# A change to a kernel

A Trainium2 kernel in Tile for eight cores. Each change is traced through the code before it is run; then its result is given, and at the end why.

## The inputs

From the reference program:

~~~python
D_MODEL = 1024
BATCH = 1
SEQ = 512
DEPTH = 1
N_HEADS = 8
HEAD_DIM = 64
ATTN_WIDTH = N_HEADS * HEAD_DIM
Q_BLOCK = 128
CONV_WIDTH = D_MODEL // 2
CONV_KERNEL = 31
N_EXPERTS = 32
TOP_K = 4
D_EXPERT = D_MODEL
SWIGLU_LIMIT = 7.0
SWIGLU_ALPHA = 1.702
MOE_BLOCK = 128
RMS_EPS = 1e-5
LN_EPS = 1e-5
N_MOD = 6
COL_SIZES = (CONV_WIDTH, CONV_WIDTH,
             ATTN_WIDTH, ATTN_WIDTH, ATTN_WIDTH,
             N_HEADS,
             D_MODEL, D_MODEL)
IN_COLS = sum(COL_SIZES)
kernel_name = "hybrid_conv_fox_moe_block"
_drawn_inputs = setup_float32
def setup_float32(seed: int = 0) -> dict:
    key = jax.random.key(0)
    ks = jax.random.split(key, 24)
    f32 = jnp.float32
    L, D = DEPTH, D_MODEL
    def nrm(k, shape, fan_in, mult=1.0):
        return jax.random.normal(k, shape, f32) * (mult * fan_in ** -0.5)
    return {
        "x": jax.random.normal(ks[0], (BATCH, SEQ, D), f32),
        "c": jax.random.normal(ks[1], (BATCH, D), f32),
        "w_ada": nrm(ks[2], (L, D, N_MOD * D), D, 0.5),
        "b_ada": 0.02 * jax.random.normal(ks[3], (L, N_MOD * D), f32),
        "norm1_g": 1.0 + 0.05 * jax.random.normal(ks[4], (L, D), f32),
        "w_in": nrm(ks[5], (L, D, IN_COLS), D),
        "b_forget": jax.random.uniform(ks[6], (L, N_HEADS), f32, 1.0, 4.0),
        "conv_w": nrm(ks[7], (L, CONV_KERNEL, CONV_WIDTH), CONV_KERNEL),
        "conv_b": 0.02 * jax.random.normal(ks[8], (L, CONV_WIDTH), f32),
        "conv_ln_g": 1.0 + 0.05 * jax.random.normal(ks[9], (L, CONV_WIDTH), f32),
        "conv_ln_b": 0.02 * jax.random.normal(ks[10], (L, CONV_WIDTH), f32),
        "w_conv_out": nrm(ks[11], (L, CONV_WIDTH, D), CONV_WIDTH),
        "w_attn_out": nrm(ks[12], (L, ATTN_WIDTH, D), ATTN_WIDTH),
        "w_out": nrm(ks[13], (L, D, D), D),
        "norm2_g": 1.0 + 0.05 * jax.random.normal(ks[14], (L, D), f32),
        "w_router": nrm(ks[15], (L, D, N_EXPERTS), D),
        "b_router": 0.01 * jax.random.normal(ks[16], (L, N_EXPERTS), f32),
        "w_exp_in": nrm(ks[17], (L, N_EXPERTS, D, 2 * D_EXPERT), D),
        "b_exp_in": 0.02 * jax.random.normal(ks[18], (L, N_EXPERTS, 2 * D_EXPERT), f32),
        "w_exp_out": nrm(ks[19], (L, N_EXPERTS, D_EXPERT, D), D_EXPERT),
        "b_exp_out": 0.02 * jax.random.normal(ks[20], (L, N_EXPERTS, D), f32),
        "final_g": 1.0 + 0.05 * jax.random.normal(ks[21], (D,), f32),
    }
def setup_float32(seed=0):
    import zlib
    import numpy as np
    out = dict(_drawn_inputs(seed))
    spreads = {}
    factors = {'norm1_g': 4.135,
     'conv_b': 6.753,
     'conv_ln_g': 5.32,
     'conv_ln_b': 23.459,
     'b_router': 14.196,
     'b_exp_in': 8.0,
     'b_exp_out': 24.911,
     'norm2_g': 3.296}
    for name, (base, spread) in spreads.items():
        noise = np.random.default_rng([zlib.crc32(name.encode()), seed]).standard_normal(out[name].shape)
        drawn = base * np.exp(spread * noise) if base else spread * noise
        out[name] = __import__('jax').numpy.asarray(drawn.astype(out[name].dtype))
    for name, factor in factors.items():
        out[name] = (out[name] * factor).astype(out[name].dtype)
    return out
def setup_inputs():
    return {k: jnp.asarray(v).astype(jnp.bfloat16) for k, v in setup_float32(0).items()}
~~~

## The kernel

This version passes the check below. Parts that the changes do not touch are left out, as marked.

~~~python
import ml_dtypes
import numpy as np
import concourse.bass as bass
from concourse import mybir
BF = mybir.dt.bfloat16
F32 = mybir.dt.float32
AF = mybir.ActivationFunctionType
OP = mybir.AluOpType
AX = mybir.AxisListType
GROUPS = [list(range(8))]
AXES = ("core_a", "core_b", "hbm")
P = 128
DBG = None
WARM1 = 6
SMAX = float(1.0 / (1.0 + np.exp(-1.702 * 7.0)))
def input_shard_spec():
    return {
        "w_ada": (None, None, AXES),
        "b_ada": (None, AXES),
        "b_forget": (None, AXES),
        "conv_w": (None, None, AXES),
        "conv_b": (None, AXES),
        "w_exp_in": (None, AXES, None, None),
        "b_exp_in": (None, AXES, None),
        "w_exp_out": (None, AXES, None, None),
    }
def _constants():
    i = np.arange(P)
    ident = np.eye(P)
    neg = np.where(i[None, :] > i[:, None], -1e30, 0.0)
    tri = (i[:, None] <= i[None, :]).astype(np.float32)
    ones = np.ones((P, P))
    iota = np.broadcast_to((i + 1.0)[None, :], (P, P))
    ident2 = (i[:, None] % 64 == np.arange(64)[None, :]).astype(np.float32)
    sel = (16 * np.arange(4)[None, :, None] + (i % 16)[:, None, None] == np.arange(64)[None, None, :]).reshape(P, 256)
    return np.concatenate([ident, neg, tri, ones, iota, ident2, sel], 1).astype(ml_dtypes.bfloat16)
def kernel(tc, ins, outs):
    nc = tc.nc
    dbg = DBG or (lambda *a: None)
    V, A, T, G, Y = nc.vector, nc.scalar, nc.tensor, nc.gpsimd, nc.sync
    cdram = nc.inline_tensor(_constants(), "kconst")
# ... lines 42 to 44 left out
    with ExitStack() as st:
        cp = st.enter_context(tc.tile_pool(name="const", bufs=1))
        dp = st.enter_context(tc.tile_pool(name="dram", bufs=1, space=bass.MemoryType.DRAM))
        ps1 = ExitStack()
        ps = ps1.enter_context(tc.tile_pool(name="ps", bufs=8, space=bass.MemoryType.PSUM))
        sched = st.enter_context(tc.manual_schedule())
        wp = st.enter_context(tc.tile_pool(name="wexp", bufs=14))
        stage = ExitStack()
        p1 = stage.enter_context(tc.tile_pool(name="p1", bufs=1))
        def bank(dt=F32):
            return ps.tile([P, 512] if dt == F32 else [P, 1024], dt, tag="b", name="b")
        def chunk(name, dt=BF):
            return wp.tile([P, 4096] if dt == BF else [P, 2048], dt, tag="w", name=name)
        def after(dma, *insts):
            for i in insts:
                tc.add_manual_dep(dma.ins, i.ins.name, mybir.DependencyInfo(mybir.DependencyClass.Sync, mybir.DependencyReason.DATA), reason="queue pacing")
            return dma
        A.preload_act_table_set("natural_log_exp_and_others")
        mTt = cp.tile([P, 8, 6], F32, name="mT")
        rcc = p1.tile([P, 4, 64], BF, name="rcc")
        rca = p1.tile([P, 4, 64], BF, name="rca")
        rg = p1.tile([P, 8, 2, 64], BF, name="rg")
        hall = cp.tile([P, 4, 1024], BF, name="hall")
        gl = cp.tile([P, 4, 4], F32, name="gl")
        ex1 = ExitStack()
        cc = ex1.enter_context(tc.collective(replica_groups=GROUPS, shared_outs=[mTt[:], rcc[:], rca[:], rg[:], hall[:], gl[:]], sems=6))
        def send(i, dst, src, **k):
            inc = cc.remote_dma_broadcast_einops(dst, src, remote_sem=cc.sems[i], **k)
            return lambda: cc.wait_inc(cc.sems[i], inc, acquire=[dst])
        c8 = cp.tile([P, 8], BF, name="c8")
        A.dma_start(out=c8[:], in_=ins["c"][0].rearrange("(k p) -> p k", p=P))
        bada = cp.tile([P, 6], BF, name="bada")
        A.dma_start(out=bada[:], in_=ins["b_ada"][0].rearrange("(k p) -> p k", p=P))
        wada = []
        for h in range(2):
            t = chunk("wada")[:, 0:3072].rearrange("p (k f) -> p k f", k=4)
            Y.dma_start(out=t, in_=ins["w_ada"][0, 512 * h:512 * (h + 1), :].rearrange("(k p) f -> p k f", p=P))
            wada.append(t)
        kc = cp.tile([P, 960], BF, name="kc")
        A.dma_start(out=kc[:], in_=cdram[:, :])
        ident, neg, tri, ones, iota = (kc[:, 128 * j:128 * (j + 1)] for j in range(5))
        ident2 = kc[:, 640:704]
        sel64 = kc[:, 704:960].rearrange("p (q f) -> p q f", q=4)
        xt = chunk("xt").rearrange("p (t d) -> p t d", t=4)
        xr = ins["x"][0].rearrange("(t p) d -> p t d", p=P)
        for t in range(4):
            Y.dma_start(out=xt[:, t], in_=xr[:, t])
        ones32 = cp.tile([P, P], F32, name="ones32")
        G.memset(ones32[:], 1.0)
        vecs = cp.tile([16, P], BF, name="vecs")
        G.dma_start(out=vecs[0:8], in_=ins["norm1_g"][:, :].rearrange("o (k p) -> (o k) p", p=P))
        G.dma_start(out=vecs[8:16], in_=ins["norm2_g"][:, :].rearrange("o (k p) -> (o k) p", p=P))
        cb = p1.tile([P, 1], BF, name="cb")
        for o in range(2):
            G.dma_start(out=cb[64 * o:64 * o + 64], in_=ins["conv_b"][:, :].rearrange("o p -> p o"))
        bfg = p1.tile([P, 1], BF, name="bfg")
        G.dma_start(out=bfg[:], in_=ins["b_forget"][:, :].to_broadcast([P, 1]))
        lnv = p1.tile([8, P], BF, name="lnv")
        G.dma_start(out=lnv[0:4].rearrange("q (r p) -> q r p", p=16), in_=ins["conv_ln_g"][0].rearrange("(r q p) -> q r p", q=4, p=16))
        G.dma_start(out=lnv[4:8].rearrange("q (r p) -> q r p", p=16), in_=ins["conv_ln_b"][0].rearrange("(r q p) -> q r p", q=4, p=16))
        cwv = p1.tile([16, P], BF, name="cwv")
        G.memset(cwv[:], 0.0)
        cwr = ins["conv_w"][0]
        G.dma_start(out=cwv[0:16, 0:64], in_=cwr[0:31:2, :])
        G.dma_start(out=cwv[0:15, 64:128], in_=cwr[1:31:2, :])
        ck = chunk("wz")
        cs_ = chunk("ws")
        cg = chunk("wg")
        kf = lambda t, o, n: t[:, o:o + 8 * n].rearrange("p (k f) -> p k f", k=8)
        wzq, wzu, wzv, wzg0 = kf(ck, 0, P), kf(ck, 1024, P), kf(ck, 2048, 65), kf(ck, 2568, P)
        wsq, wsl, wsu, wzg1 = kf(cs_, 0, P), kf(cs_, 1024, P), kf(cs_, 2048, P), kf(cs_, 3072, P)
        wsv, wsg0, wsg1 = kf(cg, 0, 65), kf(cg, 520, P), kf(cg, 1544, P)
        win = ins["w_in"][0].rearrange("(k p) f -> p k f", p=P)
        win_dmas = []
        for t, dst, src, n in ((wzq, 0, 1024, 64), (wzq, 64, 1536, 64), (wzv, 64, 2560, 1), (wzv, 0, 2048, 64), (wzu, 64, 512, 64), (wzu, 0, 0, 64),
                               (wzg0, 0, 2568, 128), (wzg1, 0, 3592, 128)):
            win_dmas.append(Y.dma_start(out=t[:, :, dst:dst + n], in_=win[:, :, bass.ds(pid * n + src, n)]))
        w1t, w2t, exp_d = [], [], []
        for e in range(4):
            w1 = ins["w_exp_in"][0, e].rearrange("(k p) f -> p k f", p=P)
            w2 = ins["w_exp_out"][0, e].rearrange("(k p) f -> p k f", p=P)
            pieces = {}
            for h in range(2):
                for g in range(2):
                    t = chunk("w1").rearrange("p (k f) -> p k f", k=8)
                    c0 = g * 1024 + h * 512
                    exp_d.append((Y, t, w1[:, :, c0:c0 + 512]))
                    pieces[h, g] = t
            w1t.append(pieces)
            l2 = []
            for h in range(2):
                t = chunk("w2").rearrange("p (k f) -> p k f", k=4)
                exp_d.append((Y, t, w2[:, 4 * h:4 * h + 4, :]))
                l2.append(t)
            w2t.append(l2)
        exp_i = iter(exp_d)
        def load(n, *gate):
            for _ in range(n):
                _y, t, src = next(exp_i)
                d = Y.dma_start(out=t, in_=src)
                if gate:
                    after(d, *gate)
        vh = p1.tile([P, 4, P], BF, name="vh")
        G.memset(vh[:], 1.0)
        vl = p1.tile([P, 4, P], BF, name="vl")
        G.memset(vl[:], 0.0)
        apad = p1.tile([P, 272], BF, name="apad")
        G.memset(apad[:], 0.0)
        ec = cp.tile([P, 8], F32, name="ec")
        A.activation(ec[:], c8[:], AF.Exp, scale=-1.0)
        V.tensor_scalar(ec[:], ec[:], 1.0, None, OP.add)
        V.reciprocal(ec[:], ec[:])
        V.tensor_tensor(ec[:], ec[:], c8[:], OP.mult)
        sT = cp.tile([P, 8, 2], BF, name="sT")
# ... lines 159 to 166 left out
        m6 = cp.tile([P, 6], F32, name="m6")
        V.tensor_reduce(m6[:], pm[:, 0:24].rearrange("p (h j t) -> p j h t", h=2, t=2), AX.XY, OP.add)
        im6 = V.tensor_add(m6[:], m6[:], bada[:])
        after(win_dmas[0], im6)
# ... lines 171 to 173 left out
        i32 = cp.tile([P, P], F32, name="i32")
        V.tensor_copy(i32[:], ident)
        def warm(n):
            b = bank()
            for _ in range(n):
                T.matmul(b[:], ident, kc[:, 0:512], start=True, stop=True)
        xT = chunk("xT").rearrange("p (k f) -> p k f", k=8)
        ss = p1.tile([P, 4], F32, name="ss")
        junkA = p1.tile([P, 1024], BF, name="junkA", tag="t1")
        junkV = p1.tile([P, 1024], BF, name="junkV", tag="t2")
        for t in range(4):
# ... lines 185 to 188 left out
            if t < 3:
                (A.copy if t == 1 else V.tensor_copy)(xT[:, :, 128 * t:128 * (t + 1)], tb)
            else:
                V.tensor_copy(xT[:, 0:4, 128 * t:128 * (t + 1)], tb[:, 0:4])
                A.copy(xT[:, 4:8, 128 * t:128 * (t + 1)], tb[:, 4:8])
            if t == 0:
                A.activation(junkA[:], xt[:, t], AF.Square, accum_out=ss[:, t:t + 1])
# ... lines 196 to 200 left out
        vT = cp.tile([P, 40], F32, name="vT")
# ... lines 202 to 207 left out
        mrow = p1.tile([8, 2, P], F32, name="mrow")
        mdram = dp.tile([8, 2, P], F32, name="mdram")
        sh2r = p1.tile([64, 8, P], F32, name="sh2r", tag="t6")
        g2b = cp.tile([P, 8, P], F32, name="g2b")
        cwS = cp.tile([P, 16], F32, name="cwS")
# ... lines 213 to 216 left out
        a1 = cp.tile([P, 8], F32, name="a1")
        V.scalar_tensor_tensor(a1[:], sc1, 1.0, vT[:, 0:8], OP.add, OP.mult)
        a2 = cp.tile([P, 8], F32, name="a2")
        shb = cp.tile([P, 8], BF, name="shb")
        shw = p1.tile([P, 8, P], BF, name="shw", tag="t3")
        A.copy(shb[:], sh1)
        for k in range(8):
            V.tensor_scalar(wsq[:, k], wzq[:, k], a1[:, k:k + 1], None, OP.mult)
        A.copy(mrow[:].rearrange("p j f -> p (j f)"), b[0:8, 0:256])
        Y.dma_start(out=mdram[:], in_=mrow[:])
        def branch_weights(name):
            t = chunk(name).rearrange("p (q d) -> p q d", q=4)
            d = []
            for q in range(4):
                d.append(Y.dma_start(out=t[:, q], in_=ins[name][0].rearrange("(r q p) d -> q r p d", q=4, p=16)[q]))
            return t, d
        wcv, wcv_d = branch_weights("w_conv_out")
        wat, wat_d = branch_weights("w_attn_out")
        Y.dma_start(out=sh2r[:], in_=mdram[:, 0].unsqueeze(0).to_broadcast([64, 8, P]))
        Y.dma_start(out=g2b[:], in_=mdram[:, 1].unsqueeze(0).to_broadcast([P, 8, P]))
        wo, wo_d = [], []
        for h in range(2):
            t = chunk("wo").rearrange("p (k d) -> p k d", k=4)
            wo_d.append(Y.dma_start(out=t, in_=ins["w_out"][0, 512 * h:512 * (h + 1)].rearrange("(k p) d -> p k d", p=P)))
            wo.append(t)
        sh2r = sh2r[:].rearrange("p k f -> p (k f)")
        g2b = g2b[:].rearrange("p k f -> p (k f)")
        for k in range(8):
            A.activation(wsv[:, k], wzv[:, k], AF.Copy, scale=a1[:, k:k + 1])
        A.activation(junkA[:], xt[:, 3], AF.Square, accum_out=ss[:, 3:4])
        A.copy(shw[:], sh1.unsqueeze(2).to_broadcast([P, 8, P]))
        for k in range(8):
            V.scalar_tensor_tensor(wsl[:, k], wzq[:, k], a1[:, k:k + 1], wsq[:, k], OP.mult, OP.subtract)
        V.scalar_tensor_tensor(junkV[:], xt[:, 2], 1.0, xt[:, 2], OP.mult, OP.mult, accum_out=ss[:, 2:3])
        V.tensor_scalar(ss[:], ss[:], 1.0 / 1024, 1e-5, OP.mult, OP.add)
        A.activation(ss[:], ss[:], AF.Ln)
        rs1 = p1.tile([P, 4], F32, name="rs1")
        A.activation(rs1[:], ss[:], AF.Exp, scale=-0.5)
        dgr = p1.tile([P, 4, P], F32, name="dgr", tag="dgr", bufs=2)
        for t in range(4):
            V.tensor_scalar(dgr[:, t], i32[:], rs1[:, t:t + 1], None, OP.mult)
        for k in range(8):
            A.activation(wsu[:, k], wzu[:, k], AF.Copy, scale=a1[:, k:k + 1])
        G.tensor_scalar(a2[:], sc2, 1.0, None, OP.add)
        G.tensor_tensor(a2[:], a2[:], vT[:, 8:16], OP.mult)
        wd = p1.tile([P, 16, P], BF, name="wd")
        for o, cw in ((0, cwT), (64, cwS[:])):
            G.tensor_tensor(wd[:, :, o:o + 64], ident2.unsqueeze(1).to_broadcast([P, 16, 64]), cw.unsqueeze(2).to_broadcast([P, 16, 64]), OP.mult)
        cbf = p1.tile([P, 1], F32, name="cbf")
        G.tensor_copy(cbf[:], cb[:])
        b1 = cp.tile([P, 2048], BF, name="b1")
        G.memset(b1[:], 0.0)
        tri32 = cp.tile([P, P], F32, name="tri32")
        G.tensor_copy(tri32[:], tri)
        brb = p1.tile([64, 32], BF, name="brb")
        G.dma_start(out=brb[:], in_=ins["b_router"][:, :].to_broadcast([64, 32]))
        wr = p1.tile([P, 8, 32], BF, name="wr")
        G.dma_start(out=wr[:], in_=ins["w_router"][0].rearrange("(k p) f -> p k f", p=P))
        b2 = p1.tile([32, 1024], BF, name="b2")
        G.dma_start(out=b2[:], in_=ins["b_exp_out"][0])
        fgb = cp.tile([64, 1024], BF, name="fgb")
        G.dma_start(out=fgb[:], in_=ins["final_g"][:].unsqueeze(0).to_broadcast([64, 1024]))
        for e in range(4):
            G.dma_start(out=b1[32 * e:32 * e + 1], in_=ins["b_exp_in"][0, e:e + 1, :])
        rowsel = cp.tile([P, 4, P], BF, name="rowsel")
        for e in range(4):
            G.tensor_copy(rowsel[:, e], ident[:, 32 * e:32 * e + 1].to_broadcast([P, P]))
        zb = cp.tile([P, 4], F32, name="zb")
        nzb = cp.tile([P, 4], F32, name="nzb")
        def zmm(b, w, start, stop):
            for k in range(8):
                T.matmul(b[:], w[:, k], xT[:, k], start=(start and k == 0), stop=(stop and k == 7))
        def zbias(wr_):
            b = bank()
            for k in range(8):
                T.matmul(b[:, 0:1], wr_[:, k], shb[:, k:k + 1], start=(k == 0), stop=(k == 7))
            return b
        bq = bank()
        zmm(bq, wsq, True, False)
        b0 = zbias(wzq)
        pv = bank()
        for t in range(4):
            for k in range(8):
                T.matmul(pv[:, 65 * t:65 * t + 65], xT[:, k, 128 * t:128 * (t + 1)], wsv[:, k], start=(k == 0), stop=(k == 7))
        zmm(bq, wsl, False, True)
        pvb = bank()
        for k in range(8):
# ... lines 304 to 306 left out
        rsb = p1.tile([P, 512], F32, name="rsb")
# ... lines 308 to 310 left out
        vb = p1.tile([P, 65], F32, name="vb")
# ... lines 312 to 314 left out
        vf = p1.tile([P, 4, 65], F32, name="vf")
        for t in range(4):
            V.scalar_tensor_tensor(vf[:, t], pv[:, 65 * t:65 * t + 65], rs1[:, t:t + 1], vb[:], OP.mult, OP.add)
        fa = p1.tile([P, 4], F32, name="fa")
        fl = p1.tile([P, 4], F32, name="fl")
# ... lines 320 to 323 left out
        tq = p1.tile([P, 512], F32, name="zt", tag="zt", bufs=3)
        HI = p1.tile([P, 512], BF, name="HI")
        LO = p1.tile([P, 512], BF, name="LO")
        qk1 = p1.tile([P, 1024], BF, name="qk1", tag="t3")
        qk2 = p1.tile([67, 1024], BF, name="qk2", tag="t1")
        QS, KS = qk1[:, 0:512], qk1[:, 512:1024]
        QH, KL = qk2[:, 0:512], qk2[:, 512:1024]
# ... lines 331 to 335 left out
        ls = p1.tile([P, 4], F32, name="ls")
# ... lines 337 to 344 left out
        nf = p1.tile([P, 4], F32, name="nf")
        nf3 = p1.tile([P, 4, 3], BF, name="nf3")
        rem = p1.tile([P, 4], F32, name="rem")
# ... lines 348 to 353 left out
        tu = p1.tile([P, 512], F32, name="zt", tag="zt", bufs=3)
# ... lines 355 to 367 left out
        sg = p1.tile([P, 512], F32, name="sg", tag="t4")
# ... lines 369 to 388 left out
        nm = p1.tile([P, 4], F32, name="nm")
        for i in range(4):
# ... lines 391 to 393 left out
            pe = p1.tile([P, 512], BF, name=f"pe{i}", tag=f"pe{i}")
# ... lines 395 to 399 left out
        sndc = p1.tile([64, 8, 64], BF, name="sndc")
        snda = p1.tile([64, 8, 64], BF, name="snda")
# ... lines 402 to 404 left out
        for i in range(4):
# ... lines 406 to 409 left out
            ptb = p1.tile([P, 512], BF, name=f"ptb{i}", tag=f"ptb{i}")
            V.tensor_copy(ptb[:, 0:n], pt[:, 0:n])
            ptbs.append(ptb)
        sgt = p1.tile([P, 8, 2, 64], BF, name="sgt")
        def gate_in(w, bz, bg):
            V.tensor_scalar(nzb[:, 2 + w:3 + w], bz[:, 0:1], -1.0, None, OP.mult)
            tg = p1.tile([P, 512], F32, name="zt", tag="zt", bufs=3)
            V.tensor_tensor(tg[:], bg[:], rsb[:], OP.mult)
            return tg
        def gate_act(w, tg):
            A.activation(tg[:], tg[:], AF.Exp, scale=-1.0, bias=nzb[:, 2 + w:3 + w])
            A.activation(tg[:], tg[:], AF.Ln, bias=1.0)
            return A.activation(sgt[:, :, w, :], tg[:].rearrange("p (s f) -> p s f", s=8), AF.Exp, scale=-1.0)
# ... lines 423 to 430 left out
        rcp = p1.tile([64, 512], F32, name="rcp", tag="t5")
# ... lines 432 to 449 left out
        mu = p1.tile([P, 64], F32, name="mu")
        V.tensor_scalar(mu[:], pmu[:, 0:64], 1.0 / 512, None, OP.mult)
        cen = p1.tile([P, 4, 64], F32, name="cen", tag="ptb0")
        V.tensor_tensor(cen[:], rcc[:], mu[:].unsqueeze(1).to_broadcast([P, 4, 64]), OP.subtract)
        sq = p1.tile([P, 4, 64], BF, name="sq")
# ... lines 455 to 464 left out
        rl = p1.tile([P, 64], F32, name="rl")
        V.tensor_scalar(rl[:], pvr[:, 0:64], 1.0 / 512, 1e-5, OP.mult, OP.add)
        A.activation(rl[:], rl[:], AF.Ln)
        A.activation(rl[:], rl[:], AF.Exp, scale=-0.5)
        tg1 = gate_in(1, b3_, bg1)
        V.tensor_tensor(cen[:], cen[:], rl[:].unsqueeze(1).to_broadcast([P, 4, 64]), OP.mult)
        V.tensor_tensor(cen[:], cen[:], lnT[:, 4:8].unsqueeze(2).to_broadcast([P, 4, 64]), OP.add)
        isg = gate_act(1, tg1)
        wgt = send(3, rg[:], sgt[:], rearrange="R p S g f -> S p R g f")
        load(3, isg)
        wgt()
        el = p1.tile([P, 4, 64], F32, name="el", tag="ptb1")
# ... lines 477 to 479 left out
        act = p1.tile([P, 4, 64], BF, name="act")
# ... lines 481 to 485 left out
        wr32 = p1.tile([P, 8, 32], F32, name="wr32")
        G.tensor_copy(wr32[:], wr[:])
        wra = p1.tile([P, 8, 32], F32, name="wra")
        G.tensor_tensor(wra[:], wr32[:], a2[:].unsqueeze(2).to_broadcast([P, 8, 32]), OP.mult)
        shr = p1.tile([P, 8, 64], F32, name="shr", tag="dgr", bufs=2)
        G.tensor_copy(shr[:], sh2.unsqueeze(2).to_broadcast([P, 8, 64]))
        xoT = p1.tile([P, 8, 64], F32, name="xoT")
# ... lines 493 to 500 left out
        m1 = p1.tile([P, 8, 64], F32, name="m1", tag="t1")
        m2 = p1.tile([P, 8, 64], F32, name="m2", tag="t2")
        mix = p1.tile([P, 8, 64], BF, name="mix", tag="pe0")
# ... lines 504 to 507 left out
        lb = p1.tile([64, 32], F32, name="lb")
        V.tensor_add(lb[:], plb[0:64, 0:32], brb[:])
        warm(3)
        x2 = p1.tile([P, 8, 64], F32, name="x2", tag="t4")
        ub = p1.tile([P, 8, 64], BF, name="ub", tag="pe1")
        sq2 = p1.tile([P, 8, 64], BF, name="sq2", tag="pe2")
        for h in range(4):
# ... lines 515 to 518 left out
            for d in (2 * h, 2 * h + 1):
                pd = px[:, 64 * d - 128 * h:64 * (d + 1) - 128 * h]
                V.scalar_tensor_tensor(x2[:, d], pd, g1[:, d:d + 1], xoT[:, d], OP.mult, OP.add)
                A.activation(ub[:, d], x2[:, d], AF.Copy, scale=a2[:, d:d + 1])
            V.tensor_tensor(sq2[:, 2 * h:2 * h + 2], x2[:, 2 * h:2 * h + 2], x2[:, 2 * h:2 * h + 2], OP.mult)
# ... lines 524 to 529 left out
        r2 = p1.tile([64, 1], F32, name="r2")
        V.tensor_scalar(r2[:], pr[0:64, 0:1], 1.0 / 1024, 1e-5, OP.mult, OP.add)
        A.activation(r2[:], r2[:], AF.Ln)
        A.activation(r2[:], r2[:], AF.Exp, scale=-0.5)
        h2s = p1.tile([64, 1024], BF, name="h2s")
        ih2 = V.scalar_tensor_tensor(h2s[:], put[0:64, :], r2[:], sh2r, OP.mult, OP.add)
        wh = send(4, hall[:], h2s[:], repeat="R (q p) f -> S (R p) q f", sizes={"q": 4})
        pl = bank()
        for k in range(8):
            T.matmul(pl[0:64, 0:32], x2[:, k, :], wra[:, k, :], start=(k == 0), stop=(k == 7))
        lg = p1.tile([64, 32], F32, name="lg")
        V.scalar_tensor_tensor(lg[:], pl[0:64, 0:32], r2[:], lb[:], OP.mult, OP.add)
        m8 = p1.tile([64, 8], F32, name="m8")
        V.max(m8[:], lg[:])
        nmx = p1.tile([64, 1], F32, name="nmx")
        V.tensor_scalar(nmx[:], m8[:, 0:1], -1.0, None, OP.mult)
        eg = p1.tile([64, 32], F32, name="egt")
        A.activation(eg[:], lg[:], AF.Exp, bias=nmx[:])
        A.preload_act_table_set("sigmoid_and_others")
        gs = p1.tile([64, 1], F32, name="gs")
        V.scalar_tensor_tensor(eg[:], lg[:], m8[:, 3:4], eg[:], OP.is_ge, OP.mult, accum_out=gs[:])
        V.reciprocal(gs[:], gs[:])
        gate = cp.tile([64, 32], F32, name="gate")
# ... lines 553 to 560 left out
        x2t = cp.tile([64, 1024], F32, name="x2t")
        x2hl = cp.tile([64, 2, 1024], BF, name="x2hl")
        b = bank()
        T.transpose(b[0:32, 0:64], gate[:], i32[0:64, 0:64])
        gT = p1.tile([32, 64], BF, name="gT")
        V.tensor_copy(gT[:], b[0:32, 0:64])
        for h in range(2):
            c = slice(512 * h, 512 * (h + 1))
            b = bank()
            T.matmul(b[0:64, :], gT[:], b2[:, c], start=True, stop=True)
            V.tensor_tensor(x2t[:, c], b[0:64, :], g2b[0:64, c], OP.mult)
            b = bank()
            for k in range(4):
# ... lines 574 to 577 left out
        ph = st.enter_context(tc.tile_pool(name="ph", bufs=1, space=bass.MemoryType.PSUM, reuse_waits="tile"))
        ps = st.enter_context(tc.tile_pool(name="ps2", bufs=2, space=bass.MemoryType.PSUM, reuse_waits="tile"))
        held = []
        for i in range(6):
            b = ph.tile([P, 512], F32, name=f"held{i}")
            T.matmul(b[:], ident, kc[:, 0:512], start=True, stop=True)
            held.append(b)
        mp = st.enter_context(tc.tile_pool(name="moe", bufs=1, reuse_waits="tile"))
        ind = mp.tile([P, 16], BF, name="ind")
        V.tensor_scalar(ind[:], gl[:].rearrange("p q e -> p (q e)"), 0.0, None, OP.is_gt)
        pp = bank()
        T.matmul(pp[:, 0:16], tri, ind[:], start=True, stop=False)
        for t in range(1, 4):
            T.matmul(pp[:, 4 * t:16], ones, ind[:, 0:16 - 4 * t], start=False, stop=(t == 3))
        pk = bank()
        for t in range(4):
            T.matmul(pk[:, 0:4], ones, ind[:, 4 * t:4 * t + 4], start=(t == 0), stop=(t == 3))
        cnt = mp.tile([1, 8], mybir.dt.int32, name="cnt")
        V.tensor_scalar(cnt[0:1, 0:4], pk[0:1, 0:4], 1.0, 128.0, OP.max, OP.min)
        pos = mp.tile([P, 4, 4], F32, name="pos")
        V.tensor_tensor(pos[:].rearrange("p q e -> p (q e)"), pp[:, 0:16], ind[:], OP.mult)
        dbg("pos", pos)
        ybs, sts, xgs, sgs = [], [], [], []
        ysum = mp.tile([P, 4, 1024], BF, name="ysum")
        rcq = [mp.tile([P, 4, 512], BF, name=f"rcq{c}") for c in range(2)]
        oall = [mp.tile([P, 4, 512], BF, name=f"oall{c}") for c in range(2)]
        cc = st.enter_context(tc.collective(replica_groups=GROUPS, shared_outs=[t[:] for t in rcq + oall], sems=4))
        def shapes():
            for e in range(4):
                n = nc.values_load(cnt[0:1, e:e + 1], engines=[mybir.EngineType.PE], min_val=1, max_val=128)
                T.move_shape([T.shape_register(e)], [[(1, n)]])
        def dyn(ap, e):
            return ap.shape_from_register(T.shape_register(e))
        def gather(e):
            cut = (lambda a: dyn(a, e)) if e else (lambda a: a)
            S = mp.tile([P, 4, P], BF, name="S", tag="S", bufs=2)
            Sg = mp.tile([P, 4, P], BF, name="Sg", tag="Sg", bufs=2)
            for q in range(4):
                V.tensor_scalar(S[:, q], iota, pos[:, q, e:e + 1], None, OP.is_equal)
            for q in range(4):
                G.tensor_scalar(Sg[:, q], S[:, q], gl[:, q, e:e + 1], None, OP.mult)
            xg = mp.tile([P, 8, P], BF, name="xg", tag="xg", bufs=2)
            for h in range(2):
                b = held[4 + h]
                for j in range(4):
                    d = 4 * h + j
                    for q in range(4):
                        T.matmul(cut(b[:, 128 * j:128 * (j + 1)]), hall[:, q, 128 * d:128 * (d + 1)], cut(S[:, q]), start=(q == 0), stop=(q == 3))
                A.copy(xg[:, 4 * h:4 * h + 4], b[:].rearrange("p (j f) -> p j f", j=4))
            sgs.append(Sg)
            xgs.append(xg)
        def expert(e, mid, between):
            Sg = sgs[e]
            xg = xgs[e]
            hm = mp.tile([P, 8, P], BF, name="hm", tag="hm", bufs=2)
            for h in range(2):
                if h:
                    mid()
                pg, pu = held[2 * h:2 * h + 2]
                for g, pp_ in ((0, pg), (1, pu)):
                    w = w1t[e][h, g]
                    for j in range(4):
                        o = pp_[:, 128 * j:128 * (j + 1)]
                        c0 = g * 1024 + h * 512 + 128 * j
                        T.matmul(dyn(o, e), b1[:, c0:c0 + 128], dyn(rowsel[:, e], e), start=True, stop=False)
                        for k in range(8):
                            T.matmul(dyn(o, e), w[:, k, 128 * j:128 * (j + 1)], dyn(xg[:, k], e), start=False, stop=(k == 7))
                sg_ = mp.tile([P, 512], F32, name="sg_", tag="sg_", bufs=2)
                A.activation(sg_[:], pg[:], AF.Sigmoid, scale=1.702)
                gm = mp.tile([P, 512], F32, name="gm", tag="gm", bufs=2)
                V.tensor_scalar(gm[:], pg[:], 7.0, None, OP.min)
                V.scalar_tensor_tensor(gm[:], sg_[:], SMAX, gm[:], OP.min, OP.mult)
                um = mp.tile([P, 512], F32, name="um", tag="um", bufs=2)
                V.tensor_scalar(um[:], pu[:], 7.0, -7.0, OP.min, OP.max)
                V.scalar_tensor_tensor(hm[:, 4 * h:4 * h + 4].rearrange("p j f -> p (j f)"), um[:], 1.0, gm[:], OP.add, OP.mult)
            b = bank(BF)
            for q in range(4):
                T.transpose(b[:, 128 * q:128 * (q + 1)], Sg[:, q], ident)
            sT_ = mp.tile([P, 4, P], BF, name=f"ST{e}")
            A.copy(sT_[:], b[:, 0:512].rearrange("p (q f) -> p q f", q=4))
            sts.append(sT_)
            between()
            yb = mp.tile([P, 1024], BF, name=f"yb{e}")
            ybs.append(yb)
            for c in range(2):
                cs = slice(512 * c, 512 * (c + 1))
                b = bank()
                for f in range(8):
                    T.matmul(b[:], hm[:, f, :], w2t[e][f // 4][:, f % 4, cs], start=(f == 0), stop=(f == 7))
                V.tensor_tensor(yb[:, cs], b[:], g2b[:, cs], OP.mult)
        def combine(c):
            cs = slice(512 * c, 512 * (c + 1))
            for q in range(4):
                b = held[4 + q] if q < 2 else bank()
                for e in range(3):
                    T.matmul(b[:], sts[e][:, q], ybs[e][:, cs], start=(e == 0), stop=(e == 2))
                (V.tensor_copy if q % 2 else A.copy)(ysum[:, q, cs], b[:])
        nothing = lambda: None
        gather(0)
        shapes()
        expert(0, nothing, lambda: gather(1))
        expert(1, nothing, lambda: gather(2))
        expert(2, nothing, lambda: gather(3))
        G.tensor_copy(x2hl[:, 0], x2t[:])
        G.tensor_tensor(x2hl[:, 1], x2t[:], x2hl[:, 0], OP.subtract)
        expert(3, lambda: combine(0), lambda: combine(1))
        A.preload_act_table_set("natural_log_exp_and_others")
        pz = held[4:6]
        waits = []
        for c in range(2):
            cs = slice(512 * c, 512 * (c + 1))
            for q in range(4):
                b = held[q]
                if q % 2 == 0:
                    T.matmul(b[:], ident, ysum[:, q, cs], start=True, stop=False)
                T.matmul(b[:], sts[3][:, q], ybs[3][:, cs], start=(q % 2 == 1), stop=True)
                if q % 2:
                    V.tensor_tensor(ysum[:, q, cs], b[:], ysum[:, q, cs], OP.add)
                else:
                    A.copy(ysum[:, q, cs], b[:])
            waits.append(send(c, rcq[c][:], ysum[:, :, cs], rearrange="R (S p) q f -> S (R p) q f", sizes={"p": 16}))
        for c in range(2):
            for w in range(2):
                T.matmul(pz[c][0:64, :], ident[0:64, 0:64], x2hl[:, w, 512 * c:512 * (c + 1)], start=(w == 0), stop=False)
        s3 = mp.tile([64, 2], F32, name="s3")
        jk = mp.tile([64, 1024], BF, name="jk")
        for c in range(2):
            waits[c]()
            for q in range(4):
                T.matmul(pz[c][0:64, :], sel64[:, q, :], rcq[c][:, q, :], start=False, stop=(q == 3))
            A.activation(jk[:, 512 * c:512 * (c + 1)], pz[c][0:64, :], AF.Square, accum_out=s3[:, c:c + 1])
        s4 = mp.tile([64, 1], F32, name="s4")
        V.tensor_add(s4[:], s3[:, 0:1], s3[:, 1:2])
        V.tensor_scalar(s4[:], s4[:], 1.0 / 1024, 1e-5, OP.mult, OP.add)
        A.activation(s4[:], s4[:], AF.Ln)
        A.activation(s4[:], s4[:], AF.Exp, scale=-0.5)
        ob = mp.tile([64, 1024], BF, name="ob")
        waits = []
        for c in range(2):
            cs = slice(512 * c, 512 * (c + 1))
            V.scalar_tensor_tensor(ob[:, cs], pz[c][0:64, :], s4[:], fgb[:, cs], OP.mult, OP.mult)
            waits.append(send(2 + c, oall[c][:], ob[:, cs], repeat="R (q p) f -> S (R p) q f", sizes={"q": 4}))
        o = outs[0][0].rearrange("(r q p) f -> r p q f", q=4, p=16)
        for c in range(2):
            waits[c]()
            for r in range(8):
                (Y if r % 2 else A).dma_start(out=o[r][:, :, 512 * c:512 * (c + 1)], in_=oall[c][16 * r:16 * (r + 1)])
~~~

## The check

Each version is built for the chip and then run in the instruction-level simulator with its race detector on. The run must end, and the outputs must be finite and agree with the reference within bounds. A version can fail by a data race, a semaphore race, a deadlock, NaN or inf, wrong values, a read of memory that it has not written, or a refusal by the build. The simulator fills memory that was never written with NaN and refuses most reads of bytes that still belong to an earlier tile. Tile gives a tile its slot at its first write; tiles of one tag take their slots in the order in which the code first writes them, while other ready work may be reordered; a deadlock over slots is found when the kernel is built. The race detector takes semaphore waits and drains, with what follows from them, as order. Queue order serves between TensorE's matmuls and transposes, except in the row-tile case below; on another engine it does not order a compute instruction's write after an earlier compute instruction's read, whatever the distance. It also counts as data races, when nothing orders them, two engines on one PSUM bank and 32-partition quadrant, reads included; two matmuls from different row tiles of one tiling mode into one bank and quadrant; and two Pool instructions in which different Q7 cores both read or both write the same 16 partitions, the cores being counted from each operand's start partition. A wait on an engine's compute instruction covers its earlier compute instructions. Most reads of SBUF or PSUM bytes last written under another tensor's name are refused, padding included.

## Change 1, to the kernel above

~~~diff
--- before.py
+++ after.py
@@ -12,6 +12,7 @@
 P = 128
 DBG = None
 WARM1 = 6
+CAP = 128.0
 SMAX = float(1.0 / (1.0 + np.exp(-1.702 * 7.0)))
 def input_shard_spec():
     return {
@@ -119,28 +120,23 @@
         for t, dst, src, n in ((wzq, 0, 1024, 64), (wzq, 64, 1536, 64), (wzv, 64, 2560, 1), (wzv, 0, 2048, 64), (wzu, 64, 512, 64), (wzu, 0, 0, 64),
                                (wzg0, 0, 2568, 128), (wzg1, 0, 3592, 128)):
             win_dmas.append(Y.dma_start(out=t[:, :, dst:dst + n], in_=win[:, :, bass.ds(pid * n + src, n)]))
+        def expert_pieces(e):
+            w1 = ins["w_exp_in"][0, e].rearrange("(k p) f -> p k f", p=P)
+            w2 = ins["w_exp_out"][0, e].rearrange("(k p) f -> p k f", p=P)
+            return [w1[:, :, g * 1024 + h * 512:g * 1024 + h * 512 + 512] for h in range(2) for g in range(2)] + [w2[:, 4 * h:4 * h + 4, :] for h in range(2)]
+        def expert_tiles():
+            w1 = {(h, g): chunk("w1").rearrange("p (k f) -> p k f", k=8) for h in range(2) for g in range(2)}
+            return w1, [chunk("w2").rearrange("p (k f) -> p k f", k=4) for h in range(2)]
         w1t, w2t, exp_d = [], [], []
         for e in range(4):
-            w1 = ins["w_exp_in"][0, e].rearrange("(k p) f -> p k f", p=P)
-            w2 = ins["w_exp_out"][0, e].rearrange("(k p) f -> p k f", p=P)
-            pieces = {}
-            for h in range(2):
-                for g in range(2):
-                    t = chunk("w1").rearrange("p (k f) -> p k f", k=8)
-                    c0 = g * 1024 + h * 512
-                    exp_d.append((Y, t, w1[:, :, c0:c0 + 512]))
-                    pieces[h, g] = t
-            w1t.append(pieces)
-            l2 = []
-            for h in range(2):
-                t = chunk("w2").rearrange("p (k f) -> p k f", k=4)
-                exp_d.append((Y, t, w2[:, 4 * h:4 * h + 4, :]))
-                l2.append(t)
-            w2t.append(l2)
+            w1, w2 = expert_tiles()
+            exp_d += zip([*w1.values(), *w2], expert_pieces(e))
+            w1t.append(w1)
+            w2t.append(w2)
         exp_i = iter(exp_d)
         def load(n, *gate):
             for _ in range(n):
-                _y, t, src = next(exp_i)
+                t, src = next(exp_i)
                 d = Y.dma_start(out=t, in_=src)
                 if gate:
                     after(d, *gate)
@@ -592,8 +588,14 @@
         pk = bank()
         for t in range(4):
             T.matmul(pk[:, 0:4], ones, ind[:, 4 * t:4 * t + 4], start=(t == 0), stop=(t == 3))
-        cnt = mp.tile([1, 8], mybir.dt.int32, name="cnt")
-        V.tensor_scalar(cnt[0:1, 0:4], pk[0:1, 0:4], 1.0, 128.0, OP.max, OP.min)
+        cnt = mp.tile([1, 9], mybir.dt.int32, name="cnt")
+        V.tensor_scalar(cnt[0:1, 0:4], pk[0:1, 0:4], 1.0, CAP, OP.max, OP.min)
+        blk = mp.tile([1, 4], F32, name="blk")
+        V.tensor_scalar(blk[:], pk[0:1, 0:4], CAP, 1.0, OP.is_gt, OP.add)
+        for j in (2, 3):
+            V.scalar_tensor_tensor(blk[:], pk[0:1, 0:4], j * CAP, blk[:], OP.is_gt, OP.add)
+        V.tensor_copy(cnt[0:1, 4:8], blk[:])
+        V.tensor_reduce(cnt[0:1, 8:9], blk[:], AX.X, OP.max)
         pos = mp.tile([P, 4, 4], F32, name="pos")
         V.tensor_tensor(pos[:].rearrange("p q e -> p (q e)"), pp[:, 0:16], ind[:], OP.mult)
         dbg("pos", pos)
@@ -606,17 +608,46 @@
             for e in range(4):
                 n = nc.values_load(cnt[0:1, e:e + 1], engines=[mybir.EngineType.PE], min_val=1, max_val=128)
                 T.move_shape([T.shape_register(e)], [[(1, n)]])
+        def overflow():
+            top = nc.values_load(cnt[0:1, 8:9], min_val=1, max_val=4)
+            with tc.If(top > 1):
+                w1, w2 = expert_tiles()
+                for e in range(4):
+                    n = nc.values_load(cnt[0:1, 4 + e:5 + e], min_val=1, max_val=4)
+                    with tc.If(n > 1):
+                        for t, src in zip([*w1.values(), *w2], expert_pieces(e)):
+                            Y.dma_start(out=t, in_=src)
+                        at = mp.tile([P, 4], F32, name="at", tag="at")
+                        V.tensor_copy(at[:], pos[:, :, e])
+                        with tc.For_i(1, n, 1):
+                            V.tensor_scalar(at[:], at[:], -CAP, None, OP.add)
+                            S = mp.tile([P, 4, P], BF, name="S", tag="S", bufs=2)
+                            Sg = mp.tile([P, 4, P], BF, name="Sg", tag="Sg", bufs=2)
+                            one_hot(S, Sg, at, e)
+                            xg = mp.tile([P, 8, P], BF, name="xg", tag="xg", bufs=2)
+                            gather_mm(S, xg, lambda a: a)
+                            hm = mp.tile([P, 8, P], BF, name="hm", tag="hm", bufs=2)
+                            up(e, w1, xg, hm, lambda a: a, nothing)
+                            sT_ = mp.tile([P, 4, P], BF, name="STx", tag="S", bufs=2)
+                            slots_t(Sg, sT_)
+                            yb = mp.tile([P, 1024], BF, name="ybx", tag="xg", bufs=2)
+                            down(w2, hm, yb)
+                            for c in range(2):
+                                cs = slice(512 * c, 512 * (c + 1))
+                                for q in range(4):
+                                    b = bank()
+                                    T.matmul(b[:], sT_[:, q], yb[:, cs], start=True, stop=True)
+                                    V.tensor_tensor(ysum[:, q, cs], b[:], ysum[:, q, cs], OP.add)
         def dyn(ap, e):
             return ap.shape_from_register(T.shape_register(e))
-        def gather(e):
-            cut = (lambda a: dyn(a, e)) if e else (lambda a: a)
-            S = mp.tile([P, 4, P], BF, name="S", tag="S", bufs=2)
-            Sg = mp.tile([P, 4, P], BF, name="Sg", tag="Sg", bufs=2)
+        def one_hot(S, Sg, at, e):
             for q in range(4):
-                V.tensor_scalar(S[:, q], iota, pos[:, q, e:e + 1], None, OP.is_equal)
+                V.tensor_scalar(S[:, q], iota, at[:, q:q + 1], None, OP.is_equal)
+            if CAP < 128:
+                V.memset(S[:, :, int(CAP):], 0.0)
             for q in range(4):
                 G.tensor_scalar(Sg[:, q], S[:, q], gl[:, q, e:e + 1], None, OP.mult)
-            xg = mp.tile([P, 8, P], BF, name="xg", tag="xg", bufs=2)
+        def gather_mm(S, xg, cut):
             for h in range(2):
                 b = held[4 + h]
                 for j in range(4):
@@ -624,24 +655,27 @@
                     for q in range(4):
                         T.matmul(cut(b[:, 128 * j:128 * (j + 1)]), hall[:, q, 128 * d:128 * (d + 1)], cut(S[:, q]), start=(q == 0), stop=(q == 3))
                 A.copy(xg[:, 4 * h:4 * h + 4], b[:].rearrange("p (j f) -> p j f", j=4))
+        def gather(e):
+            S = mp.tile([P, 4, P], BF, name="S", tag="S", bufs=2)
+            Sg = mp.tile([P, 4, P], BF, name="Sg", tag="Sg", bufs=2)
+            one_hot(S, Sg, pos[:, :, e], e)
+            xg = mp.tile([P, 8, P], BF, name="xg", tag="xg", bufs=2)
+            gather_mm(S, xg, (lambda a: dyn(a, e)) if e else (lambda a: a))
             sgs.append(Sg)
             xgs.append(xg)
-        def expert(e, mid, between):
-            Sg = sgs[e]
-            xg = xgs[e]
-            hm = mp.tile([P, 8, P], BF, name="hm", tag="hm", bufs=2)
+        def up(e, w1, xg, hm, cut, mid):
             for h in range(2):
                 if h:
                     mid()
                 pg, pu = held[2 * h:2 * h + 2]
                 for g, pp_ in ((0, pg), (1, pu)):
-                    w = w1t[e][h, g]
+                    w = w1[h, g]
                     for j in range(4):
                         o = pp_[:, 128 * j:128 * (j + 1)]
                         c0 = g * 1024 + h * 512 + 128 * j
-                        T.matmul(dyn(o, e), b1[:, c0:c0 + 128], dyn(rowsel[:, e], e), start=True, stop=False)
+                        T.matmul(cut(o), b1[:, c0:c0 + 128], cut(rowsel[:, e]), start=True, stop=False)
                         for k in range(8):
-                            T.matmul(dyn(o, e), w[:, k, 128 * j:128 * (j + 1)], dyn(xg[:, k], e), start=False, stop=(k == 7))
+                            T.matmul(cut(o), w[:, k, 128 * j:128 * (j + 1)], cut(xg[:, k]), start=False, stop=(k == 7))
                 sg_ = mp.tile([P, 512], F32, name="sg_", tag="sg_", bufs=2)
                 A.activation(sg_[:], pg[:], AF.Sigmoid, scale=1.702)
                 gm = mp.tile([P, 512], F32, name="gm", tag="gm", bufs=2)
@@ -650,21 +684,28 @@
                 um = mp.tile([P, 512], F32, name="um", tag="um", bufs=2)
                 V.tensor_scalar(um[:], pu[:], 7.0, -7.0, OP.min, OP.max)
                 V.scalar_tensor_tensor(hm[:, 4 * h:4 * h + 4].rearrange("p j f -> p (j f)"), um[:], 1.0, gm[:], OP.add, OP.mult)
+        def slots_t(Sg, sT_):
             b = bank(BF)
             for q in range(4):
                 T.transpose(b[:, 128 * q:128 * (q + 1)], Sg[:, q], ident)
+            A.copy(sT_[:], b[:, 0:512].rearrange("p (q f) -> p q f", q=4))
+        def down(w2, hm, yb):
+            for c in range(2):
+                cs = slice(512 * c, 512 * (c + 1))
+                b = bank()
+                for f in range(8):
+                    T.matmul(b[:], hm[:, f, :], w2[f // 4][:, f % 4, cs], start=(f == 0), stop=(f == 7))
+                V.tensor_tensor(yb[:, cs], b[:], g2b[:, cs], OP.mult)
+        def expert(e, mid, between):
+            hm = mp.tile([P, 8, P], BF, name="hm", tag="hm", bufs=2)
+            up(e, w1t[e], xgs[e], hm, lambda a: dyn(a, e), mid)
             sT_ = mp.tile([P, 4, P], BF, name=f"ST{e}")
-            A.copy(sT_[:], b[:, 0:512].rearrange("p (q f) -> p q f", q=4))
+            slots_t(sgs[e], sT_)
             sts.append(sT_)
             between()
             yb = mp.tile([P, 1024], BF, name=f"yb{e}")
             ybs.append(yb)
-            for c in range(2):
-                cs = slice(512 * c, 512 * (c + 1))
-                b = bank()
-                for f in range(8):
-                    T.matmul(b[:], hm[:, f, :], w2t[e][f // 4][:, f % 4, cs], start=(f == 0), stop=(f == 7))
-                V.tensor_tensor(yb[:, cs], b[:], g2b[:, cs], OP.mult)
+            down(w2t[e], hm, yb)
         def combine(c):
             cs = slice(512 * c, 512 * (c + 1))
             for q in range(4):
@@ -673,6 +714,9 @@
                     T.matmul(b[:], sts[e][:, q], ybs[e][:, cs], start=(e == 0), stop=(e == 2))
                 (V.tensor_copy if q % 2 else A.copy)(ysum[:, q, cs], b[:])
         nothing = lambda: None
+        def last():
+            combine(1)
+            overflow()
         gather(0)
         shapes()
         expert(0, nothing, lambda: gather(1))
@@ -680,7 +724,7 @@
         expert(2, nothing, lambda: gather(3))
         G.tensor_copy(x2hl[:, 0], x2t[:])
         G.tensor_tensor(x2hl[:, 1], x2t[:], x2hl[:, 0], OP.subtract)
-        expert(3, lambda: combine(0), lambda: combine(1))
+        expert(3, lambda: combine(0), last)
         A.preload_act_table_set("natural_log_exp_and_others")
         pz = held[4:6]
         waits = []
@@ -700,7 +744,7 @@
             for w in range(2):
                 T.matmul(pz[c][0:64, :], ident[0:64, 0:64], x2hl[:, w, 512 * c:512 * (c + 1)], start=(w == 0), stop=False)
         s3 = mp.tile([64, 2], F32, name="s3")
-        jk = mp.tile([64, 1024], BF, name="jk")
+        jk = mp.tile([64, 1024], BF, name="jk", tag="sg_", bufs=2)
         for c in range(2):
             waits[c]()
             for q in range(4):
@@ -711,7 +755,7 @@
         V.tensor_scalar(s4[:], s4[:], 1.0 / 1024, 1e-5, OP.mult, OP.add)
         A.activation(s4[:], s4[:], AF.Ln)
         A.activation(s4[:], s4[:], AF.Exp, scale=-0.5)
-        ob = mp.tile([64, 1024], BF, name="ob")
+        ob = mp.tile([64, 1024], BF, name="ob", tag="gm", bufs=2)
         waits = []
         for c in range(2):
             cs = slice(512 * c, 512 * (c + 1))
~~~

### Trace

**Step 1. Hunks in order.**
- `CAP = 128.0`: new constant.
- `expert_pieces` and `expert_tiles` replace the inline loop that built `exp_d`. They touch pool tag "w" and the HBM slices; `load` now unpacks two items.
- `cnt` grows from 8 to 9 int32. A new `blk` [1,4] F32 is computed on V from bank `pk`, and `cnt[4:8]` and `cnt[8:9]` are written.
- `overflow()` is new: register loads on every engine, nested `tc.If`, `tc.For_i`. It uses tags "w", "at", "S", "Sg", "xg", "hm", "sg_", "gm", "um", the banks `held[0..5]`, `bank()` and `ysum`.
- `gather` is split into `one_hot` and `gather_mm`. `expert` is split into `up`, `slots_t` and `down`.
- `last` runs `combine(1)` and then `overflow()` in expert 3's `between`.
- `jk` moves to tag "sg_" and `ob` to tag "gm".

**Step 2. Weight order.** Does each tile still receive its own slice? `expert_tiles` builds keys (0,0), (0,1), (1,0), (1,1), then two w2 tiles. `expert_pieces` lists `for h ... for g` with columns 0, 1024, 512, 1536, then w2 rows `4*h`. The old code used `c0 = g * 1024 + h * 512` in the same order. For e=0 the third pair is key (1,0) with columns 512:1024, and for e=3 the last is w2 h=1. Chunk creation order is unchanged. `zip` yields pairs, and `t, src = next(exp_i)` matches them.

**Step 3. The counts.** `cnt[0:1, 0:4]` is clipped to 1..128 as before. For a count of 64, `blk` = (64>128)+1 = 1; j=2 adds (64>256)=0 and j=3 adds (64>384)=0. A count of 512 gives 1+1+1+1 = 4, which is `max_val=4`. Each `scalar_tensor_tensor` has one PSUM and one SBUF input, which respects the limit of one PSUM tensor input stated in the Trainium skill's PSUM page. The in-place `blk` reads and writes the same element. All operands start at partition 0. `cnt[4:8]` is converted by `tensor_copy`, and column 8 by `tensor_reduce(..., OP.max)` over four fp32 values.

Could the reduction meet a low-precision check? A max selects one element and accumulates no sum, and its values are small integers. The printed lines show no lossy accumulation. Whether the builder objects to an int32 output of max cannot be read here, so a small doubt remains.

Bytes read later are columns 0..3 by `shapes`, 8 by `top`, and 4..7 by `n`. All are written under the name `cnt`. The bank `pk` is read only by V, and its slot is reused only after those reads.

**Step 4. `gather` refactor.** `one_hot(S, Sg, pos[:, :, e], e)` passes a [P,4] view with step 4. `at[:, q:q+1]` is element (q,e), exactly the old `pos[:, q, e:e + 1]`, and still a [P,1] scalar. `if CAP < 128` is false at build, so the memset is absent. `gather_mm` gets the identity for e=0 and `dyn` for e=1..3, as before. `gather(0)` therefore still fills all 128 columns of each slice in `held[4]` and `held[5]`, ahead of `shapes()`.

**Step 5. `expert` refactor.** In `up`, the first trip (h=0, g=0, j=0) writes `held[0][:, 0:128]` with the bias row under `start=True`, then k=0..7. The middle trip h=1 calls `mid()` first and then uses `held[2:4]`. The last slice is `held[3][:, 384:512]`. `cut` is `dyn(a, e)`, the same as before. `hm` is allocated before `up`, as before. `slots_t` transposes into one BF bank; `down` writes `yb`. Tile creation moves slightly (`sT_` before the bank), but first writes keep their order. Bank creation inside `down` is unchanged.

**Step 6. Order of `ysum`.** Is `ysum` complete before overflow adds to it? `combine(0)` runs in expert 3's `mid`, and `combine(1)` runs first in `last`. All eight (q,c) pieces exist. Overflow adds, and the tail then adds expert 3 through `sts[3]` and `ybs[3]`. Expert 3's first block is not in `ysum` yet, so nothing is counted twice.

**Step 7. Values on the taken branch.** With n=2 the loop runs once: `at` = pos−128, so a pos of 129 matches iota 1 and pos 0 becomes −128, which matches nothing. With n=4, the third trip has pos−384, covering 385..512. `at` carries over between trips. The products use full width, so every column read was written. These values are right.

**Step 8. Slots with `overflow` inside expert 3.** `hm` of expert 3 is live, since `down(w2t[3], hm, yb)` comes afterwards. The tag has two slots. Overflow creates four more `hm` tiles, one per static e. Does e=1 demand the live slot? Allocation draws from the free slots: e=0 takes the one left by expert 2's `hm`; after its `down` that slot is free, and e=1 takes it again, up to e=3. Strict rotation would deadlock at e=1, but the allocator is a free pool, not a ring.

**Step 9. The other tags.**
- Tag "w": 14 slots, with two held by `w2t[3]`. Expert 3's four w1 pieces are read before `last`, and six new ones fit. Each e rewrites all six tiles before its loop reads them.
- Tag "S": S and STx occupy two; S3 was last read before.
- Tag "Sg": Sg3 ends at `slots_t`, before `between`.
- Tag "xg": `xgs[3]` ends at `up`; xg and ybx make two.
- PSUM: no `bank()` tile is open at the `last` call after `combine(1)`, so two suffice.

No cycle of waits forms.

**Step 10. Is the branch entered?** The passing version drops every token past position 128 of an expert, yet agrees with the reference. Mean load is 512·4/32 = 64 tokens. Most likely every count is at most 128, `top` is 1, and the bodies are skipped. What then runs includes `values_load` on all engines plus a branch. No send from the second collective precedes it on this core, and the body holds no remote operation, so cores that branch differently would not disturb semaphore counts.

Could a skipped body leave a later wait unsatisfied? Tile generates the semaphores around `If`, which it schedules as one unit. The printed kernel adds no manual dependency into the body: `after` is not called there.

**Step 11. Shape registers and tables.** PE registers 0..3 are set by `shapes`. The last `dyn` use is in `up` for e=3, before the branch. Sigmoid in the body finds the set preloaded earlier, and Ln/Exp follow the later preload on both paths.

**Step 12. `jk` and `ob`.** [64,1024] BF is 2048 bytes per partition, as is [P,512] F32. The old readers of "sg_" and "gm" are V instructions that Tile tracks, optional ones included. `jk` is only written. `ob` has each half written before its send reads it, and no later tile of "gm" exists. Space falls by 4096 bytes against well under 200 added.

**Step 13. Weighing.** The main path is unchanged arithmetic. The riskiest new access is overflow's `hm` beside the live one, closed by `bufs=2` with a slot taken from the free ones. Next is the int32 maximum, where a refusal is possible but nothing printed supports it. Third, the w tiles are created in the outer `If` and first written in an inner one, which depends on how the builder scopes tiles. The forecast is a pass, with build refusal or a slot deadlock as the residual risks.

Verdict before the run: it passes the check (chance of passing: 73 in 100).

### Result

The version deadlocked.

~~~text
concourse.bass_interp.DeadlockException: Deadlock detected!
Tile hm_2231 (needed by I-2143, BassTileConditionalBlock from kernel.py::613) is waiting for a slot of tag 'hm' (without tag= or offset=, a tile's tag is its name) of pool 'moe' (bufs=2); only 1 of that tag's slots is held (by hm_1925), but this control-flow block can't start until as many are free as its body uses.
If the tiles on a line above must be live at the same time, raise bufs= for their tag or give some of them another tag.
Core 0, ins I-3328, InstMatmult from kernel.py::697 deadlocked waiting for instruction I-2736, InstMatmult from kernel.py::639 to start in instruction I-3328
Core 0, ins I-3328, InstMatmult from kernel.py::697 deadlocked waiting for instruction I-3324, InstMatmult from kernel.py::639 to start in instruction I-3328
Core 0, ins I-3328, InstMatmult from kernel.py::697 deadlocked waiting for instruction I-2143, BassTileConditionalBlock from kernel.py::613 to start in instruction I-3328
Core 0, ins I-3329, InstMatmult from kernel.py::697 deadlocked waiting for instruction I-3328, InstMatmult from kernel.py::697 to start in instruction I-3329
Core 0, ins I-3329, InstMatmult from kernel.py::697 deadlocked waiting for instruction I-3030, InstMatmult from /op
~~~

## Trying a fix

The message, cut at its end, says that block I-2143, line 613 (`with tc.If(top > 1):`), cannot start: it waits for tag 'hm' of pool 'moe', where hm_1925 holds one of two slots. Counted from the hunk headers, line 697 is the matmul of `down` and 639 the one of `overflow`. `last` puts `overflow()` inside `between()`, before `down(w2t[3], hm, yb)`. Expert 3's `hm` is therefore live, and its last readers, I-3328 among them, wait for the block. Four unrolled `hm` tiles make the block claim both slots at entry. Step 8 wrongly let it start with one and recycle that one inside. A repair must release expert 3's `hm` before the block. Calling `overflow()` after `expert(3, ...)` does so without the space of more slots; `combine(1)` can stay.

~~~diff
--- before.py
+++ after.py
@@ -715,7 +715,4 @@
                 (V.tensor_copy if q % 2 else A.copy)(ysum[:, q, cs], b[:])
         nothing = lambda: None
-        def last():
-            combine(1)
-            overflow()
         gather(0)
         shapes()
@@ -725,5 +722,6 @@
         G.tensor_copy(x2hl[:, 0], x2t[:])
         G.tensor_tensor(x2hl[:, 1], x2t[:], x2hl[:, 0], OP.subtract)
-        expert(3, lambda: combine(0), last)
+        expert(3, lambda: combine(0), lambda: combine(1))
+        overflow()
         A.preload_act_table_set("natural_log_exp_and_others")
         pz = held[4:6]
~~~

With `overflow()` after `down`, no later instruction reads expert 3's `hm`, so both slots can be released before the block. Its `w2` tiles and both banks are finished too. `ysum` still holds experts 0 to 2 before the additions, and the tail adds expert 3's first block afterwards. No tile or byte is added. The remaining risk is a fault the deadlock hid, such as a race around the nested blocks or the outer weight tiles; that risk is moderate. Chance of passing: 80 in 100.

The patched version passed the check.

The run confirms that `overflow()` after expert 3's `down` lets the order be found; the patched version was not run on a chip. The patch cures the fault for the check and removes nothing of the overflow path. It gives up only that block's place ahead of `down`. If, as step 10 expects, no count exceeds 128, the values of the taken branch remain unproven. "A repair must release expert 3's `hm` before the block" said too much: the message also offers more slots or another tag, and neither was tried here.

## Why change 1 failed

The message itself gives the rule: where, as with 'hm' here, the body's tiles of a tag are all its own, a control-flow block starts only when as many of that tag's slots are free as its body uses. A slot that would come free inside the body does not count toward that start. Before the change no conditional block stood between the filling of `hm` and its last read, so two slots were enough for the experts in turn.

On a chip. The build stops while the instructions are being ordered, so no program exists and nothing reaches a chip.

The trace in hindsight. Step 8 went wrong. It found the right place, then closed the question with "Allocation draws from the free slots: e=0 takes the one left by expert 2's `hm`; after its `down` that slot is free, and e=1 takes it again". That assumes slots are handed out one by one inside the `If`, where the demand is met before the block starts. Step 10 itself said that Tile schedules an `If` "as one unit", but did not apply this to slots.

Step 9's "No cycle of waits forms" is false for the same reason, and so is step 13's "closed by `bufs=2` with a slot taken from the free ones". Step 13's third worry, "w" tiles created in the outer `If` and first written in an inner one, did no harm in the check: the patched version keeps that arrangement. Step 3's doubt about the int32 maximum also came to nothing, since the patched version keeps that line and passed.

To carry over. When a control-flow block such as a `tc.If` is placed between a tile's write and its last read, that tile's slot may still be held when the block is to start. Where the body does not use that tile itself, count the slots of its tag that the whole body uses, unrolled Python loops included and at most `bufs`, against the slots free before the block. The body's own tiles can share slots, as the four `hm` tiles of the patched version share two, but do not count on releases inside the body to let it start with fewer.
